# A change to a kernel

A Trainium2 kernel in Tile. Each change is traced through the code before it is run; then its result is given, and at the end why.

## The inputs

From the reference program:

~~~python
D_MODEL = 1024
BATCH = 1
SEQ = 128
DEPTH = 2
DEC_BATCH = 1
DEC_SEQ = 512
PAST_LEN = 128
GRID_W = 64
D_MIX = D_MODEL
A_HEADS = 4
A_QK = 64
A_V = 2 * A_QK
A_WIDTH = A_HEADS * A_V
B_HEADS = 4
B_DK = 64
B_DV = 64
B_WIDTH = B_HEADS * B_DV
B_QKV = B_HEADS * (2 * B_DK + B_DV)
C_HEADS = 4
C_DK = 64
C_DV = 64
C_KEYS = C_HEADS * C_DK
C_WIDTH = C_HEADS * C_DV
SHORT_CONV = 3
DELTA_CHUNK = 64
HGRN_CHUNK = 16
Q_BLOCK = 128
ROPE_BASE = 10000.0
D_FF = ((8 * D_MODEL // 3 + 255) // 256) * 256
ALPHA = (2 * DEPTH) ** 0.25
BETA_INIT = (8 * DEPTH) ** -0.25
LN_EPS = 1e-5
RMS_EPS = 1e-6
IN_SPLITS = (A_HEADS * 2 * A_QK, A_HEADS * 2 * A_QK, A_WIDTH,
             B_QKV, B_WIDTH, 2 * B_HEADS, 2 * B_HEADS,
             C_KEYS, 2 * C_KEYS, C_WIDTH, C_WIDTH)
D_IN = sum(IN_SPLITS)
kernel_name = 'hybrid_diff_delta_hgrn2_dit_step'
~~~

The reference program's inputs, by name, type and shape:

~~~text
x_prompt: float32 [1, 128, 1024]
x_sample: float32 [1, 512, 1024]
cache_attn_k: float32 [1, 2, 128, 4, 128]
cache_attn_v: float32 [1, 2, 128, 4, 128]
state_delta: float32 [1, 2, 2, 4, 64, 64]
state_hgrn: float32 [1, 2, 2, 4, 64, 64]
c: float32 [1, 1024]
c_ctx: float32 [1024]
w_mod: float32 [2, 1024, 6144]
b_mod: float32 [2, 6144]
w_in: float32 [2, 1024, 3856]
conv_w: float32 [2, 3, 768]
delta_a_log: float32 [2, 2, 4]
delta_dt_bias: float32 [2, 2, 4]
delta_norm: float32 [2, 64]
hgrn_lb: float32 [2, 2, 256]
hgrn_norm: float32 [2, 64]
diff_lambda: float32 [2, 4, 64]
diff_norm: float32 [2, 128]
w_out: float32 [2, 1024, 1024]
ln_g: float32 [2, 2, 1024]
ln_b: float32 [2, 2, 1024]
w_ffn_in: float32 [2, 1024, 5632]
w_ffn_out: float32 [2, 2816, 1024]
~~~

## The kernel

This version passes the check below. Parts that the changes do not touch are left out, as marked.

~~~python
import math
from contextlib import ExitStack
import numpy as np
import concourse.bass as bass
import concourse.tile as tile
from concourse import mybir
from concourse._compat import with_exitstack
F32 = mybir.dt.float32
F32R = mybir.dt.float32r
U8 = mybir.dt.uint8
AF = mybir.ActivationFunctionType
ALU = mybir.AluOpType
AX = mybir.AxisListType
PSUM = bass.MemoryType.PSUM
DRAM = bass.MemoryType.DRAM
P = 128
D = 1024
DEPTH = 2
NLAT = 512
NPRO = 128
NTOK = NLAT + NPRO
NT = NTOK // P
LT = NLAT // P
KT = D // P
DIN = 3856
DFF = 2816
NFF = DFF // P
AH = 4
ALPHA = (2 * DEPTH) ** 0.25
LN_EPS = 1e-5
RMS_EPS = 1e-6
GRID_W = 64
C_AQ, C_AK, C_AV, C_BQKV, C_BG, C_CQ, C_CF, C_CI = 0, 512, 1024, 1536, 2304, 2576, 2832, 3344
NB = 272
FF_PARTS = ((0, 8), (8, 16), (16, 22))
_CONST = {}
def _const_arrays():
    if _CONST:
        return _CONST["f"], _CONST["m"], _CONST["o"]
    r = np.arange(P)[:, None]
    t = np.arange(P)[None, :]
    same = (r // 64) == (t // 64)
    rc = r % 64
    tc = np.arange(64)[None, :]
    parts = {
        "ident": r == t,
# ... lines 47 to 67 left out
    d = np.arange(P) % 64
    pos = np.where((d < half)[:, None], (tok // GRID_W)[None, :], (tok % GRID_W)[None, :]).astype(np.float32)
    ang = pos * inv_freq[d % nf][:, None]
    sgn = np.where((d % half) < nf, -1.0, 1.0).astype(np.float32)[:, None]
    parts["cos"] = np.cos(ang)
    parts["sin"] = np.sin(ang) * sgn
    offs, cols, n = {}, [], 0
    for k, a in parts.items():
        a = np.ascontiguousarray(np.broadcast_to(a, (P, a.shape[1])).astype(np.float32))
        offs[k] = (n, n + a.shape[1])
        n += a.shape[1]
        cols.append(a)
    m = [((rc // (2 * b)) == (tc // (2 * b))) & ((rc // b) != (tc // b)) for b in (1, 2, 4, 8, 16, 32)]
    _CONST["f"] = np.concatenate(cols, 1)
# ... lines 82 to 92 left out
):
# ... lines 94 to 96 left out
    cp = ctx.enter_context(tc.tile_pool(name="cp", bufs=1, side="left"))
    praw = ctx.enter_context(tc.tile_pool(name="praw", bufs=3, side="left"))
    phl = ctx.enter_context(tc.tile_pool(name="phl", bufs=4, side="left"))
    dr = ctx.enter_context(tc.tile_pool(name="dr", bufs=1, space=DRAM))
    PS = {}
    def psum_phase(name, tags, alias):
        if PS:
            PS["cm"].__exit__(None, None, None)
            PS.clear()
        PS["cm"] = tc.tile_pool(name=f"ps_{name}", bufs=1, space=PSUM, reuse_waits="tile")
        PS["pool"] = PS["cm"].__enter__()
        PS["tags"] = tags
        PS["alias"] = alias
    def psB(cls, name):
        t = PS["alias"].get(cls, cls)
        banks, bufs = PS["tags"][t]
        assert banks == 2
        return PS["pool"].tile([P, 2, 512], F32, tag=f"ps_{t}", bufs=bufs, name=name)
    def psS(cls, name):
        t = PS["alias"].get(cls, cls)
        banks, bufs = PS["tags"][t]
        if banks == 2:
            return psB(cls, name)[:, 0, :]
        return PS["pool"].tile([P, 512], F32, tag=f"ps_{t}", bufs=bufs, name=name)
    psum_phase("init", {"B": (2, 2), "S": (1, 4)}, {"t": "B", "m": "S", "x": "S"})
    V, A, G, S = nc.vector, nc.scalar, nc.gpsimd, nc.sync
    def mm(out, lhsT, rhs, start=True, stop=True):
        nc.tensor.matmul(out, lhsT, rhs, start=start, stop=stop)
    def tt(eng, out, a, b, op):
        eng.tensor_tensor(out, a, b, op)
    def bc(ap, axis, n):
        a = ap.unsqueeze(axis)
        sh = list(a.shape)
        sh[axis] = n
        return a.to_broadcast(sh)
    loaded = {}
    def load_consts(pool, first, last):
        names = list(offs)
        names = names[names.index(first):names.index(last) + 1]
        a, b = offs[first][0], offs[last][1]
        t = pool.tile([P, b - a], F32, tag=f"c_{first}", name=f"c_{first}")
        S.dma_start(t, constf[:, a:b])
        for n in names:
            loaded[n] = t[:, offs[n][0] - a:offs[n][1] - a]
    def K(name):
        return loaded[name]
    load_consts(cp, "ident", "identc")
    hmask = cp.tile([P, 6 * 64], U8, name="hmask")
    hmf = cp.tile([P, 6 * 64], F32, tag="dl", name="hmf")
# ... lines 146 to 148 left out
    NR = 2 * 18 + 8 + 16
    prow = cp.tile([NR, P], F32, name="prow")
    for l in range(DEPTH):
        S.dma_start(prow[18 * l:18 * l + 18, :], conv_w[l].rearrange("t (b p) -> (t b) p", p=P))
    S.dma_start(prow[36:44, :], hgrn_lb.rearrange("d l (b p) -> (d l b) p", p=P))
    S.dma_start(prow[44:52, :], c.rearrange("o (k p) -> (o k) p", p=P))
    S.dma_start(prow[52:60, :], c_ctx.rearrange("(k p) -> k p", p=P))
    pcol = cp.tile([P, NR], F32, name="pcol")
    ps0 = psS("x", "ps_par")
    nc.tensor.transpose(ps0[:, :NR], prow, ident[:NR, :NR])
    V.tensor_copy(pcol, ps0[:, :NR])
    convc = pcol[:, 0:36].rearrange("p (l t b) -> p l t b", l=2, t=3)
    cm = cp.tile([P, KT, 32], F32, name="cm")
# ... lines 162 to 165 left out
    lbm = cp.tile([P, 2, 2], F32, name="lbm")
    lbe = cp.tile([P, 2, DEPTH, 2], F32, name="lbe")
    lbs = cp.tile([P, 2, 2], F32, name="lbs")
# ... lines 169 to 176 left out
    lbv = cp.tile([P, DEPTH, 2, 2], F32, name="lbv")
    lbi = cp.tile([P, DEPTH, 2, 2], F32, name="lbi")
    G.memset(lbv[:, 0], 0.0)
    for l in range(1, DEPTH):
        tt(V, lbv[:, l], lbe[:, :, 0, :], lbe[:, :, l, :], ALU.add)
        tt(V, lbv[:, l], lbv[:, l], lbe[:, :, 0, :], ALU.subtract)
    V.tensor_scalar(lbi, lbv, -1.0, 1.0, ALU.mult, ALU.add)
    nhalf = cp.tile([P, 8], F32, name="nhalf")
    G.memset(nhalf, -0.5)
    prm = []
    for l in range(DEPTH):
        d = {}
        lam_init = 0.8 - 0.6 * math.exp(-0.3 * l)
        dl = cp.tile([P, 2, 2, 64], F32, tag="dl", name=f"dl{l}")
        S.dma_start(dl.rearrange("p a b d -> p (a b d)"),
                    diff_lambda[l].rearrange("f d -> (f d)").partition_broadcast(P))
        pr = cp.tile([P, 2, 64], F32, tag="dlp", name=f"dlp{l}")
        tt(V, pr, dl[:, :, 0, :], dl[:, :, 1, :], ALU.mult)
        sm = cp.tile([P, 2], F32, tag="dls", name=f"dls{l}")
        V.tensor_reduce(sm, pr, axis=AX.X, op=ALU.add)
        A.activation(sm, sm, AF.Exp)
        d["nlam"] = cp.tile([P, 1], F32, name=f"nlam{l}")
        tt(V, d["nlam"], sm[:, 1:2], sm[:, 0:1], ALU.subtract)
        V.tensor_scalar_add(d["nlam"], d["nlam"], -lam_init)
        d["dn"] = cp.tile([P, P], F32, name=f"dn{l}")
        S.dma_start(d["dn"], diff_norm[l].partition_broadcast(P))
        V.tensor_scalar_mul(d["dn"], d["dn"], 1.0 - lam_init)
        for nm, src in (("bn", delta_norm), ("cn", hgrn_norm)):
            d[nm] = cp.tile([P, 64], F32, name=f"{nm}{l}")
            S.dma_start(d[nm], src[l].partition_broadcast(P))
        ga = cp.tile([P, 2, 2, 4], F32, tag="ga", name=f"ga{l}")
# ... lines 208 to 211 left out
        d["ea"] = cp.tile([P, 2, 2, 2], F32, name=f"ea{l}")
        d["dt"] = cp.tile([P, 2, 2, 2], F32, name=f"dt{l}")
# ... lines 214 to 216 left out
        V.tensor_scalar_mul(d["ea"], d["ea"], -1.0)
        prm.append(d)
    modrow = [dr.tile([2, 6 * D], F32, name=f"modrow{l}") for l in range(DEPTH)]
    xs1 = [dr.tile([NTOK, D], F32, name=f"xs_{l}") for l in range(DEPTH)]
    xs2 = [dr.tile([NTOK, D], F32, name=f"xf_{l}") for l in range(DEPTH - 1)]
    osc = [dr.tile([NTOK, D], F32, name=f"osc{l}") for l in range(DEPTH)]
    gsc = [dr.tile([NTOK, 512], F32, name=f"gsc{l}") for l in range(DEPTH)]
    vsc = [dr.tile([NTOK, 512], F32, name=f"vsc{l}") for l in range(DEPTH)]
    cqs = [dr.tile([256, NTOK], F32, name=f"cqs{l}") for l in range(DEPTH)]
    cfs = [dr.tile([512, NTOK], F32, name=f"cfs{l}") for l in range(DEPTH)]
    cis = [dr.tile([NTOK, 256], F32, name=f"cis{l}") for l in range(DEPTH)]
    qksc = [dr.tile([2, AH, P, NTOK], F32, name=f"qksc{l}") for l in range(DEPTH)]
    def xin(l, tau):
        if l > 0:
            return xs2[l - 1][tau * P:(tau + 1) * P, :]
        return x_sample[0, tau * P:(tau + 1) * P, :] if tau < LT else x_prompt[0]
    WB = [3]
    def raw_unit(src, kt, n):
        raw = praw.tile([P, 1024], F32, tag="raw", name="raw")
        rv = raw[:, :kt * n].rearrange("p (k n) -> p k n", k=kt)
        S.dma_start(rv, src)
        return raw, rv
    def unit(src, kt, n):
        raw, _ = raw_unit(src, kt, n)
        hl = phl.tile([P, 2, 1024], F32R, tag="hl", name="hl")
        A.copy(hl[:, 0, :kt * n], raw[:, :kt * n])
        tt(V, hl[:, 1, :kt * n], raw[:, :kt * n], hl[:, 0, :kt * n].bitcast(F32), ALU.subtract)
        return hl[:, :, :kt * n].rearrange("p x (k n) -> p x k n", k=kt)
    PASSES = ((0, 0), (0, 1), (1, 0))
    def gemm_T(u, xT, name):
        out = []
        for h in range(2):
            ps = psS("g", f"{name}_{h}")
            for k in range(KT):
                for i, (wi, xi) in enumerate(PASSES):
                    mm(ps[:, :320], u[:, wi, k, :], xT[:, xi, k, h * 320:(h + 1) * 320],
                       start=(k == 0 and i == 0), stop=(k == KT - 1 and i == 2))
            out.append(ps[:, :320])
        return out
    def gemm_N(ps, n, aT, tau, units, first=True, last=True):
        tot = sum(len(ks) for _, ks in units)
        j = 0
        for u, ks in units:
            for i, k in enumerate(ks):
                for q, (wi, xi) in enumerate(PASSES):
                    mm(ps[:, :n], aT[:, xi, k, tau * P:(tau + 1) * P], u[:, wi, i, :],
                       start=(first and j == 0 and q == 0), stop=(last and j == tot - 1 and q == 2))
                j += 1
    def colunit(w, c0, n=P):
        return unit(w[:, c0:c0 + n].rearrange("(k p) n -> p k n", p=P), KT, n)
    def rowunit(w, k0, nk, c0, n):
        return unit(w[k0 * P:(k0 + nk) * P, c0:c0 + n].rearrange("(k p) n -> p k n", p=P), nk, n)
    def modulation(l, chunks, pool, mtag=("ms", 2), btag=("bm", 2)):
        for j in chunks:
            ps = psS("m", f"psm{l}_{j}")
            for u in range(4):
                _, rv = raw_unit(w_mod[l][u * 256:(u + 1) * 256, j * 512:(j + 1) * 512]
                                 .rearrange("(k p) n -> p k n", p=P), 2, 512)
                for i in range(2):
                    k = 2 * u + i
                    g = 32 * (k % 4)
                    mm(ps[g:g + 32, :], cm[:, k, :], rv[:, i, :], start=(k < 4), stop=(k >= 4))
            ms = pool.tile([P, 512], F32, tag=mtag[0], bufs=mtag[1], name=f"ms{l}_{j}")
            A.copy(ms, ps)
            bm = pool.tile([2, 512], F32, tag=btag[0], bufs=btag[1], name=f"bm{l}_{j}")
            S.dma_start(bm, b_mod[l][j * 512:(j + 1) * 512].partition_broadcast(2))
            ps2 = psS("m", f"psn{l}_{j}")
            mm(ps2[:2, :], K("sel"), ms)
            tt(V, bm, ps2[:2, :], bm, ALU.add)
            S.dma_start(modrow[l][:, j * 512:(j + 1) * 512], bm)
            yield
    def rowload(pool, src, tag):
        t = pool.tile([P, D], F32, tag=tag, bufs=1, name=tag)
        S.dma_start(t, src.partition_broadcast(P))
        return t
    def modvec(l, i, j):
        return modrow[l][j, i * D:(i + 1) * D]
    def to_T(src, xT, tau, name):
        ps = psB("t", name)
        pv = ps.rearrange("p a (b t) -> p (a b) t", t=P)
        for k in range(KT):
            nc.tensor.transpose(pv[:, k, :], src[:, k * P:(k + 1) * P], ident)
        hi = xT[:, 0, :, tau * P:(tau + 1) * P]
        A.copy(hi, pv)
        tt(V, xT[:, 1, :, tau * P:(tau + 1) * P], pv, hi.bitcast(F32), ALU.subtract)
    def affine_rows(pool, l, si, mi, gsrc, bsrc):
        out = []
        for j in range(2):
            sc = rowload(pool, modvec(l, si, j), f"sc{j}")
            sh = rowload(pool, modvec(l, mi, j), f"sh{j}")
            V.tensor_scalar_add(sc, sc, 1.0)
            out.append([sc, sh])
        if gsrc is not None:
            for sc, sh in out:
                tmp = pool.tile([P, D], F32, tag="w4", bufs=WB[0], name="aft")
                tt(G, tmp, sc, bsrc, ALU.mult)
                tt(G, sh, sh, tmp, ALU.add)
                tt(G, sc, sc, gsrc, ALU.mult)
        return out
    def ln_finish(pool, r, st, g, b, dst, rows, xT, tau, name):
        mv = pool.tile([P, 2], F32, tag="mv", bufs=2, name=f"mv{name}")
        V.bn_aggr(mv, st)
        rs = pool.tile([P, 2], F32, tag="rs", bufs=2, name=f"rs{name}")
        V.tensor_scalar_add(rs[:, 0:1], mv[:, 1:2], LN_EPS)
        tt(G, rs[:, 0:1], rs[:, 0:1], nhalf[:, 0:1], ALU.pow)
        V.tensor_scalar(r, r, mv[:, 0:1], rs[:, 0:1], ALU.subtract, ALU.mult)
        if rows is not None:
            xm = pool.tile([P, D], F32, tag="w4", bufs=WB[0], name=f"xm{name}")
            tt(V, xm, r, rows[0], ALU.mult)
            tt(V, xm, xm, rows[1], ALU.add)
            to_T(xm, xT, tau, f"pt{name}")
        xo = pool.tile([P, D], F32, tag="w4", bufs=WB[0], name=f"xo{name}")
        tt(G, xo, r, g, ALU.mult)
        tt(G, xo, xo, b, ALU.add)
        S.dma_start(dst, xo)
    def pipelined(gens, width):
        todo, live = list(gens), []
        while todo or live:
            while todo and len(live) < width:
                live.append(todo.pop(0))
            for g in list(live):
                if next(g, 0) == 0:
                    live.remove(g)
                yield
    def hgrn_local(l, taus, hp, st, hqm):
        X = {}
        for tau in taus:
            tsl = slice(tau * P, (tau + 1) * P)
            n_ = f"{l}_{tau}"
            q = hp.tile([P, 4, P], F32, tag="hQ", bufs=NT, name=f"hq{n_}")
            f = hp.tile([P, 4, P], F32, tag="hf", bufs=NT, name=f"hf{n_}")
            v = hp.tile([P, 256], F32, tag="hv", bufs=NT, name=f"hv{n_}")
# ... lines 349 to 353 left out
            Kr = hp.tile([P, 4, P], F32, tag="hK", bufs=NT, name=f"hK{n_}")
            T = hp.tile([P, 4, P], F32, tag="hT", bufs=NT, name=f"hT{n_}")
            aD = hp.tile([P, 4, 64], F32, tag="haD", bufs=NT, name=f"haD{n_}")
            X[tau] = dict(q=q, f=f, v=v, Q=q, K=Kr, T=T, aD=aD, Tv=f, To=0)
        def diag(x, rhs, nm):
            ps = psS("h", nm)
            pv = ps[:, :256].rearrange("p (h t) -> p h t", t=64)
            for h in range(4):
                for c_ in range(2):
                    cs = slice(64 * c_, 64 * c_ + 64)
                    mm(pv[cs, h, :], x["K"][:, h, cs], rhs[:, h, cs])
            return pv
        for tau in taus:
            x = X[tau]
            V.tensor_scalar(x["K"], x["f"], -1.0, 1.0, ALU.mult, ALU.add)
            tt(V, x["aD"], diag(x, x["q"], f"ph0_{l}_{tau}"), bc(K("identc"), 1, 4), ALU.mult)
            tt(G, x["Q"], x["q"], x["f"], ALU.mult)
        yield
        for i, n in enumerate((1, 2, 4, 8, 16, 32, 64)):
            nb = P // (2 * n)
            for tau in taus:
                x = X[tau]
                Q, Kr, T, Tv = x["Q"], x["K"], x["T"], x["Tv"]
                def half(ap, d, u):
                    return ap[64 * d:64 * d + 64].rearrange("p h (b u n) -> p h b u n", u=2, n=n)[:, :, :, u, :]
# ... lines 379 to 384 left out
                else:
                    aT = hp.tile([P, 4, P], F32, tag="haT", bufs=NT, name=f"haT{l}_{tau}")
# ... lines 387 to 399 left out
                    def tb(u):
                        y = Tv[64 * d:64 * d + 64].rearrange("p h (b u) -> p h b u", u=2)[:, :, :, u]
                        return y.unsqueeze(3).to_broadcast([64, 4, nb, n])
# ... lines 403 to 409 left out
        for tau in taus:
# ... lines 411 to 416 left out
            kn = hp.tile([P, 4, P], F32, tag="hkn", bufs=1, name=f"hkn{n_}")
# ... lines 418 to 422 left out
            Ab = hp.tile([P, 4, 64], F32, tag="hA", bufs=NT, name=f"hA{n_}")
# ... lines 424 to 426 left out
    def head_norm_out(l, tau, o, gcol, pool, name):
        sq = pool.tile([P, 4, 64], F32, tag="hn_sq", bufs=2, name=f"sq{name}")
        tt(G, sq, o, o, ALU.mult)
        ss = pool.tile([P, 4], F32, tag="hn_ss", bufs=2, name=f"ss{name}")
        V.tensor_reduce(ss, sq, axis=AX.X, op=ALU.add)
        V.tensor_scalar(ss, ss, 1.0 / 64, RMS_EPS, ALU.mult, ALU.add)
        tt(G, ss, ss, nhalf[:, 0:4], ALU.pow)
        gt = pool.tile([P, 4, 64], F32, tag="hn_g", bufs=1, name=f"g{name}")
        S.dma_start(gt.rearrange("p h d -> p (h d)"), gsc[l][tau * P:(tau + 1) * P, gcol:gcol + 256])
        tt(V, o, o, bc(ss, 2, 64), ALU.mult)
        tt(G, o, o, gt, ALU.mult)
        S.dma_start(osc[l][tau * P:(tau + 1) * P, 512 + gcol:768 + gcol], o.rearrange("p h d -> p (h d)"))
    def hgrn(l, hp, hqm):
        st, Sst = {}, [hp.tile([P, 4, 64], F32, name=f"hS{l}_{t}") for t in range(LT)]
        for d in range(2):
            S.dma_start(Sst[0 if d == 0 else LT - 1][64 * d:64 * d + 64],
                        state_hgrn[0, l, d].rearrange("h k v -> k h v"))
        def out(tau):
            Q, _, _, aT, v = st[tau]
            ps = psS("h", f"pho{l}_{tau}")
            for h in range(4):
                hs = slice(h * 64, h * 64 + 64)
                if tau < LT:
                    mm(ps[:, hs], Q[:, h, :], Sst[tau][:, h, :], start=True, stop=False)
                mm(ps[:, hs], aT[:, h, :], v[:, hs], start=(tau == LT), stop=True)
            o = hp.tile([P, 4, 64], F32, tag="ho", bufs=1, name=f"ho{l}_{tau}")
            A.copy(o.rearrange("p h d -> p (h d)"), ps[:, :256])
            head_norm_out(l, tau, o, 256, hp, f"h{l}_{tau}")
        yield from hgrn_local(l, list(range(NT)), hp, st, hqm)
        for d in range(2):
            S.dma_start(new_state_hgrn[0, l, d].rearrange("h k v -> k h v"), st[LT][2][64 * d:64 * d + 64])
        out(LT)
        yield
        for i in range(LT - 1):
            for d in range(2):
                a = i if d == 0 else LT - 1 - i
                b = a + 1 if d == 0 else a - 1
                ds_ = slice(64 * d, 64 * d + 64)
                tt(V, Sst[b][ds_], Sst[a][ds_], bc(st[a][1][ds_], 2, 64), ALU.mult)
                tt(V, Sst[b][ds_], Sst[b][ds_], st[a][2][ds_], ALU.add)
        for tau in range(LT):
            out(tau)
            yield
    def delta_prep(l, cv, bb, dp):
        R = {}
        ps = psS("d1", f"pds{l}")
        for tau in range(NT):
            tsl = slice(tau * P, (tau + 1) * P)
            sq = dp.tile([P, 4, P], F32, tag="t2k", bufs=8, name=f"dsq{l}_{tau}")
# ... lines 476 to 478 left out
        rn = dp.tile([P, 2, NT, 2, 2], F32, name=f"rn{l}")
        for tau in range(NT):
# ... lines 481 to 483 left out
        nh = dp.tile([P, 2 * NT * 4], F32, name=f"nh{l}")
        G.memset(nh, -0.5)
        tt(G, rn.rearrange("p k t e a -> p (k t e a)"), rn.rearrange("p k t e a -> p (k t e a)"), nh, ALU.pow)
        rq8 = dp.tile([P, NT, 2, 2], F32, name=f"rq8{l}")
# ... lines 488 to 490 left out
        beta = dp.tile([P, NT, 8], F32, name=f"beta{l}")
        g = dp.tile([P, NT, 8], F32, name=f"dg{l}")
        t1 = dp.tile([P, NT, 8], F32, name=f"dt1{l}")
# ... lines 494 to 500 left out
        A.activation(t1, t1, AF.Ln, bias=1.0)
# ... lines 502 to 505 left out
        ps = psS("d1", f"pdc{l}")
# ... lines 507 to 515 left out
        ex = dp.tile([P, 4, NT, 8], F32, name=f"dex{l}")
        A.activation(ex.rearrange("p k t j -> p (k t j)"), ps[:, :4 * NT * 8], AF.Exp)
        R["eb"], R["ebl"] = ex[:, 0], ex[:, 1]
        gl = dp.tile([P, 2, NT, 4], F32, name=f"dgl{l}")
# ... lines 520 to 522 left out
        sM = dp.tile([P, NT, 8], F32, name=f"dsM{l}")
        sv = dp.tile([P, NT, 8], F32, name=f"dsv{l}")
        sk = dp.tile([P, NT, 8], F32, name=f"dsk{l}")
        for d in range(2):
            def v(x):
                return x.rearrange("p t (e d a) -> p t e d a", e=2, d=2)[:, :, :, d, :]
# ... lines 529 to 533 left out
    def delta_local(l, tau, cv, R, dp, st):
        tsl = slice(tau * P, (tau + 1) * P)
        n_ = f"{l}_{tau}"
        def t2k(name):
            return dp.tile([P, 2, 2, 2, 64], F32, tag="t2k", bufs=8, name=f"{name}{n_}")
        def flat(t):
            return t.rearrange("p e d a s -> p (e d a) s")
# ... lines 541 to 554 left out
        E, ET = expo
        ps = psB("d2", f"pdkq{n_}")
# ... lines 557 to 564 left out
        M = t2k("M")
        mi = K("minc").rearrange("p (d s) -> p d s", d=2)
        AT = st["AT"]
# ... lines 568 to 573 left out
        def masked(b, nm):
            mb = t2k(nm)
            for e in range(2):
                tt(G, mb[:, e], M[:, e], bc(lv[:, b], 2, 2), ALU.mult)
            return mb
        Z = masked(0, "Z")
        tt(V, flat(Z), K("identc").unsqueeze(1).to_broadcast([P, 8, 64]), flat(Z), ALU.subtract)
        X = t2k("X")
        V.transpose(X.rearrange("p e d a s -> p (e d a s)"), Z.rearrange("p e d a s -> p (e d a s)"))
        for b in range(1, 6):
# ... lines 584 to 590 left out
            Y = t2k(f"Y{b}")
# ... lines 592 to 600 left out
            if b < 5:
                Zn = t2k(f"Z{b}")
                V.transpose(Zn.rearrange("p e d a s -> p (e d a s)"), X.rearrange("p e d a s -> p (e d a s)"))
                Z = Zn
        ps = psS("d1", f"pdt{n_}")
# ... lines 606 to 609 left out
        vn = dp.tile([P, 2, 2, 64], F32, tag="dvn", bufs=2, name=f"dvn{n_}")
# ... lines 611 to 617 left out
        ps = psS("d1", f"pdu{n_}")
# ... lines 619 to 624 left out
        ps = psB("d2", f"pdw{n_}")
# ... lines 626 to 633 left out
    def delta_step(l, ns, Sin, Sout, R, st, dp, name):
        ps = psB("dc", f"pdc{name}")
# ... lines 636 to 648 left out
        kd = dp.tile([P, 2, 2, 64], F32, tag="dkd", bufs=2, name=f"dkd{name}")
        for d, (tau, c_, cs) in enumerate(where):
            eb = R["ebl"][cs, tau].rearrange("p (e d a) -> p e d a", e=2, d=2)[:, :, d, :]
            tt(G, kd[cs], st["kn"][cs, tau], bc(eb, 3, 64), ALU.mult)
        for d, (tau, c_, cs) in enumerate(where):
# ... lines 654 to 658 left out
        for d, (tau, c_, cs) in enumerate(where):
# ... lines 660 to 667 left out
    def delta_out(l, tau, cv, R, st, Sn, dp):
# ... lines 669 to 678 left out
        o = dp.tile([P, 2, 2, 64], F32, tag="do", bufs=2, name=f"do{n_}")
        ps = psB("d2", f"pdqs{n_}")
# ... lines 681 to 689 left out
        t = dp.tile([P, 2, 2, 2, 64], F32, tag="t2k", bufs=8, name=f"dqs{n_}")
# ... lines 691 to 696 left out
        oh = dp.tile([P, 4, 64], F32, tag="doh", bufs=1, name=f"doh{n_}")
# ... lines 698 to 700 left out
    def delta(l, cv, bb, dp):
        R = delta_prep(l, cv, bb, dp)
        st = {
            "AT": dp.tile([P, NT, 2, 2, 2, 64], F32, name=f"dAT{l}"),
            "u": dp.tile([P, NT, 2, 2, 2, 64], F32, name=f"du{l}"),
            "wT": dp.tile([P, NT, 4, P], F32, name=f"dwT{l}"),
            "kn": dp.tile([P, NT, 2, 2, 64], F32, name=f"dkn{l}"),
        }
        NCH = 2 * LT
        Ss = dp.tile([P, 2, NCH, 2, 64], F32, name=f"dSs{l}")
# ... lines 711 to 714 left out
        Sp = dp.tile([P, 2, 2, 2, 64], F32, name=f"dSp{l}")
        Sf = dp.tile([P, 2, 2, 64], F32, name=f"dSf{l}")
        G.memset(Sp, 0.0)
        done = set()
        def local(tau):
            yield from delta_local(l, tau, cv, R, dp, st)
            done.add(tau)
        def need(*taus):
            while not done.issuperset(taus):
                yield
        def out(tau):
            if tau < LT:
                delta_out(l, tau, cv, R, st, lambda n: Ss[:, :, n], dp)
            else:
                delta_out(l, tau, cv, R, st, lambda n: Sp[:, :, n - 2 * LT], dp)
# ... lines 730 to 752 left out
    def attn_tail(l, h, row0, ps_o, r, ap_, name):
        dn = prm[l]["dn"]
        sm = ap_.tile([P, 4], F32, tag="asm", bufs=4, name=f"asm{name}")
        junk = ap_.tile([P, P], F32, tag="ajk", bufs=1, name=f"ajk{name}")
        o = ap_.tile([P, P], F32, tag="ao", bufs=3, name=f"ao{name}")
        A.copy(o, ps_o)
        A.activation(junk, o, AF.Square, accum_out=sm[:, 0:1])
# ... lines 760 to 765 left out
    def softmax_pair(l, views, nk, ap_, name):
        nm = ap_.tile([P, 2], F32, tag="anm", bufs=4, name=f"anm{name}")
        r = ap_.tile([P, 2], F32, tag="ar", bufs=4, name=f"ar{name}")
        es = []
        for m in range(2):
            V.tensor_reduce(nm[:, m:m + 1], views[m], axis=AX.XY if len(views[m].shape) == 3 else AX.X,
                            op=ALU.max, negate=True)
            e = ap_.tile([P, NTOK], F32, tag="ae", bufs=5, name=f"ae{name}_{m}")
# ... lines 774 to 778 left out
        ri = ap_.tile([P, 3], F32, tag="ari", bufs=4, name=f"ari{name}")
# ... lines 780 to 783 left out
    def attention(l, h, ap_):
        n_ = f"{l}_{h}"
        qf = ap_.tile([P, NTOK], F32, tag="aqf", bufs=1, name=f"aqf{n_}")
        kf = ap_.tile([P, NTOK], F32, tag="akf", bufs=1, name=f"akf{n_}")
        S.dma_start(qf, qksc[l][0, h])
        S.dma_start(kf, qksc[l][1, h])
        vf = ap_.tile([P, NT + 1, P], F32, tag="avf", bufs=2, name=f"avf{n_}")
# ... lines 791 to 793 left out
        ck = ap_.tile([P, P], F32, tag="ack", bufs=1, name=f"ack{n_}")
        S.dma_start(ck, cache_attn_k[0, l, :, h, :])
        qh = ap_.tile([P, 2, NLAT], F32R, tag="aqh", bufs=2, name=f"aqh{n_}")
        kh = ap_.tile([P, 2, NTOK], F32R, tag="akh", bufs=2, name=f"akh{n_}")
        ps = psS("pt", f"pack{n_}")
        nc.tensor.transpose(ps[:, :P], ck, ident)
        nc.tensor.transpose(ps[:, P:2 * P], kf[:, NLAT:], ident)
        kp = ap_.tile([P, P], F32, tag="akp", bufs=1, name=f"akp{n_}")
        A.copy(kp, ps[:, P:2 * P])
        S.dma_start(new_attn_k[0, l, :, h, :], kp)
        A.copy(qh[:, 0], qf[:, :NLAT])
        tt(V, qh[:, 1], qf[:, :NLAT], qh[:, 0].bitcast(F32), ALU.subtract)
        A.copy(kh[:, 0, :NLAT], kf[:, :NLAT])
        A.copy(kh[:, 0, NLAT:], ps[:, :P])
        tt(V, kh[:, 1, :NLAT], kf[:, :NLAT], kh[:, 0, :NLAT].bitcast(F32), ALU.subtract)
        tt(V, kh[:, 1, NLAT:], ps[:, :P], kh[:, 0, NLAT:].bitcast(F32), ALU.subtract)
        for qt in range(LT):
            nn = f"{n_}_{qt}"
            views = []
            for m in range(2):
                ms = slice(64 * m, 64 * m + 64)
                ps = psB("as", f"pas{nn}_{m}")
                for i, (qi, ki) in enumerate(PASSES):
                    for hf in range(2):
                        mm(ps[:, hf, :320], qh[ms, qi, qt * P:(qt + 1) * P], kh[ms, ki, hf * 320:(hf + 1) * 320],
                           start=(i == 0), stop=(i == 2))
                views.append(ps[:, :, :320])
            p, ri = softmax_pair(l, views, NTOK, ap_, nn)
            pt = psS("pt", f"pat{nn}").rearrange("p (b t) -> p b t", t=P)
            po = psS("po", f"pao{nn}")
            for kt in range(LT):
                nc.tensor.transpose(pt[:, kt, :], p[:, kt * P:(kt + 1) * P], ident)
            nc.tensor.transpose(po[:, P:2 * P], p[:, LT * P:], ident)
            pT = ap_.tile([P, NT, P], F32, tag="apT", bufs=2, name=f"apT{nn}")
            A.copy(pT[:, :LT], pt)
            A.copy(pT[:, LT], po[:, P:2 * P])
            for kt in range(NT):
                mm(po[:, :P], pT[:, kt, :], vf[:, kt if kt < LT else NT],
                   start=(kt == 0), stop=(kt == NT - 1))
            attn_tail(l, h, qt * P, po[:, :P], ri[:, 0:1], ap_, nn)
            yield
        nn = f"{n_}_p"
        ps = psB("as", f"pas{nn}")
        for m in range(2):
            ms = slice(64 * m, 64 * m + 64)
            mm(ps[:, m, :P], qf[ms, NLAT:], kf[ms, NLAT:])
        p, ri = softmax_pair(l, [ps[:, 0, :P], ps[:, 1, :P]], P, ap_, nn)
        ps = psS("pt", f"pat{nn}")
        nc.tensor.transpose(ps[:, :P], p[:, :P], ident)
        pT = ap_.tile([P, NT, P], F32, tag="apT", bufs=2, name=f"apT{nn}")
        A.copy(pT[:, 0], ps[:, :P])
        po = psS("po", f"pao{nn}")
        mm(po[:, :P], pT[:, 0], vf[:, LT])
        attn_tail(l, h, NLAT, po[:, :P], ri[:, 0:1], ap_, nn)
    def pool(name, side):
        cm_ = tc.tile_pool(name=name, bufs=1, side=side, reuse_waits="tile")
        return cm_, cm_.__enter__()
    def close(cm_):
        cm_.__exit__(None, None, None)
    xTc, xTp = pool("xT_0", "left")
    xT = xTp.tile([P, 2, KT, NTOK], F32R, name="xT0")
    ic, ip = pool("init", "right")
    for _ in modulation(0, range(0, 4), ip):
        pass
    rows = affine_rows(ip, 0, 1, 0, None, None)
    for tau in range(NT):
        xt = ip.tile([P, D], F32, tag="xt", bufs=3, name=f"xt{tau}")
        S.dma_start(xt, xin(0, tau))
        xm = ip.tile([P, D], F32, tag="xmi", bufs=2, name=f"xmi{tau}")
        rw = rows[0 if tau < LT else 1]
        tt(V, xm, xt, rw[0], ALU.mult)
        tt(G, xm, xm, rw[1], ALU.add)
        to_T(xm, xT, tau, f"pti{tau}")
    close(ic)
    def halves(t):
        return t.rearrange("p (h t) -> p h t", h=2)
    def evac(z, ps, func, scale=1.0):
        for hf in range(2):
            A.activation(halves(z)[:, hf], ps[hf], func, scale=scale)
    def gate_out(l, src, nrm, tau, gcol, wp):
        gt = wp.tile([P, 4, 64], F32, tag="gt", bufs=1, name=f"gt{l}_{tau}_{gcol}")
        A.activation(gt.rearrange("p h d -> p (h d)"), src, AF.Silu)
        tt(G, gt, gt, bc(nrm, 1, 4), ALU.mult)
        S.dma_start(gsc[l][tau * P:(tau + 1) * P, gcol:gcol + 256], gt.rearrange("p h d -> p (h d)"))
    def proj_B(l, xT, cv, bb, wp):
        W = w_in[l]
        for i in range(6):
            ps = gemm_T(colunit(W, C_BQKV + i * P), xT, f"pbq{l}_{i}")
            cb = wp.tile([P, 644], F32, tag="cb", bufs=2, name=f"cb{l}_{i}")
            for z in (0, 513, 643):
                G.memset(cb[:, z:z + (2 if z == 513 else 1)], 0.0)
            A.copy(cb[:, 1:321], ps[0])
            A.copy(cb[:, 321:513], ps[1][:, :192])
            A.copy(cb[:, 515:643], ps[1][:, 192:])
            ca = wp.tile([P, 642], F32, tag="ca", bufs=2, name=f"ca{l}_{i}")
            G.tensor_scalar(ca, cb[:, 1:643], convc[:, l, 1, i:i + 1], None, ALU.mult)
            V.scalar_tensor_tensor(ca, cb[:, 0:642], convc[:, l, 0, i:i + 1], ca, ALU.mult, ALU.add)
            V.scalar_tensor_tensor(ca, cb[:, 2:644], convc[:, l, 2, i:i + 1], ca, ALU.mult, ALU.add)
            A.activation(cv[:, i, :NLAT], ca[:, :NLAT], AF.Silu)
            A.activation(cv[:, i, NLAT:], ca[:, 514:642], AF.Silu)
        us = [(rowunit(W, k0, nk, C_BG, NB), list(range(k0, k0 + nk))) for k0, nk in ((0, 3), (3, 3), (6, 2))]
        for tau in range(NT):
            ps = psS("n", f"pbg{l}_{tau}")
            gemm_N(ps, NB, xT, tau, us)
            gate_out(l, ps[:, :256], prm[l]["bn"], tau, 0, wp)
            for kd in range(2):
                V.tensor_copy(bb[:, tau, kd].rearrange("p (e d a) -> p e d a", e=2, d=2),
                              ps[:, 256 + 8 * kd:264 + 8 * kd].rearrange("p (d a e) -> p e d a", d=2, e=2))
    def proj_C(l, xT, wp):
        W = w_in[l]
        for i in range(4):
            ps = gemm_T(colunit(W, C_CF + i * P), xT, f"pcf{l}_{i}")
            d_, a_ = i // 2, i % 2
            z = wp.tile([P, NTOK], F32, tag="cb", bufs=2, name=f"cf{l}_{i}")
            evac(z, ps, AF.Sigmoid)
            V.tensor_scalar(z, z, lbi[:, l, d_, a_:a_ + 1], lbv[:, l, d_, a_:a_ + 1], ALU.mult, ALU.add)
            S.dma_start(cfs[l][i * P:(i + 1) * P, :], z)
            yield
        for i in range(2):
            ps = gemm_T(colunit(W, C_CQ + i * P), xT, f"pcq{l}_{i}")
            z = wp.tile([P, NTOK], F32, tag="cb", bufs=2, name=f"cq{l}_{i}")
# ... lines 915 to 917 left out
        us = [(rowunit(W, 2 * i, 2, C_CI, 512), [2 * i, 2 * i + 1]) for i in range(4)]
        for tau in range(NT):
            ps = psS("n", f"pci{l}_{tau}")
            gemm_N(ps, 512, xT, tau, us)
            z = wp.tile([P, 256], F32, tag="ca", bufs=2, name=f"ci{l}_{tau}")
# ... lines 923 to 926 left out
    def proj_A(l, xT, wp):
        W = w_in[l]
        us = [(rowunit(W, 2 * i, 2, C_AV, 512), [2 * i, 2 * i + 1]) for i in range(4)]
        for tau in range(NT):
            ps = psS("n", f"pav{l}_{tau}")
            gemm_N(ps, 512, xT, tau, us)
            avt = wp.tile([P, 512], F32, tag="ca", bufs=2, name=f"avt{l}_{tau}")
# ... lines 934 to 940 left out
        for h in range(AH):
            for qk, c0, sc in ((0, C_AQ, 0.125), (1, C_AK, 1.0)):
                ps = gemm_T(colunit(W, c0 + h * P), xT, f"paq{l}_{h}_{qk}")
                z = wp.tile([P, NTOK], F32, tag="cb", bufs=2, name=f"az{l}_{h}_{qk}")
                evac(z, ps, AF.Copy, sc)
                zs = wp.tile([P, NLAT], F32, tag="ca", bufs=2, name=f"azs{l}_{h}_{qk}")
                V.stream_shuffle(zs, z[:, :NLAT], swap)
                tt(G, zs, zs, sinT, ALU.mult)
                tt(V, z[:, :NLAT], z[:, :NLAT], cosT, ALU.mult)
                tt(V, z[:, :NLAT], z[:, :NLAT], zs, ALU.add)
                S.dma_start(qksc[l][qk, h], z)
                yield
    def run(*gens):
        gens = list(gens)
        while gens:
            for g in list(gens):
                for _ in range(g[1]):
                    if next(g[0], 0) == 0:
                        gens.remove(g)
                        break
    for l in range(DEPTH):
        dc, dp = pool(f"D{l}", "right")
        cv = dp.tile([P, 6, NTOK], F32, name=f"cv{l}")
        bb = dp.tile([P, NT, 2, 8], F32, name=f"bb{l}")
        load_consts(dp, "le", "sin")
        psum_phase(f"M0{l}", {"g": (1, 4), "n": (1, 4)}, {})
        proj_B(l, xT, cv, bb, dp)
        def mods():
            yield from modulation(l, range(4, 12), dp, ("cb", 2), ("ca", 2))
            if l + 1 < DEPTH:
                yield from modulation(l + 1, range(0, 4), dp, ("cb", 2), ("ca", 2))
        def proj_AC():
            yield from proj_A(l, xT, dp)
            yield from proj_C(l, xT, dp)
        psum_phase(f"M1{l}", {"g": (1, 2), "d1": (1, 2), "d2": (2, 1), "dc": (2, 1)}, {"n": "g", "m": "g"})
        loc, chn = delta(l, cv, bb, dp)
        run((loc, 2), (chn, 1), (proj_AC(), 1),
            (mods(), 1))
        close(dc)
        close(xTc)
        hc, hp = pool(f"H{l}", "right")
        hqm = [[hp.tile([P, 4, P], F32, name=f"hqm{l}_{i}_{j}") for j in range(2)] for i in range(6)]
        for t_ in hqm:
            G.memset(t_[0], 0.0)
            G.memset(t_[1], 0.0)
        tc_, ap_ = pool(f"T{l}", "left")
        def attn():
            for h in range(AH):
                yield from attention(l, h, ap_)
        psum_phase(f"M2{l}", {"as": (2, 2), "pt": (1, 1), "po": (1, 1), "h": (1, 2)}, {})
        run((hgrn(l, hp, hqm), 1), (attn(), 2))
        close(tc_)
        close(hc)
        psum_phase(f"M3{l}", {"n": (1, 4), "t": (2, 2)}, {})
        x2c, x2p = pool(f"x2_{l}", "left")
        xT2 = x2p.tile([P, 2, KT, NTOK], F32R, name=f"xT2_{l}")
        oc, op_ = pool(f"o{l}", "right")
        oT = op_.tile([P, 2, KT, NTOK], F32R, name=f"oT{l}")
        lc, lp = pool(f"L{l}", "left")
        WB[0] = 3
        for tau in range(NT):
            on = lp.tile([P, D], F32, tag="w4", bufs=WB[0], name=f"on{l}_{tau}")
            S.dma_start(on, osc[l][tau * P:(tau + 1) * P, :])
            to_T(on, oT, tau, f"pto{l}_{tau}")
        lg, lb_ = rowload(lp, ln_g[l, 0], "lg"), rowload(lp, ln_b[l, 0], "lb")
        rows = affine_rows(lp, l, 4, 3, lg, lb_)
        r = [None] * NT
        st = [None] * NT
        def residual(ps, gate, x, rt, nh, stt):
            cs = slice(nh * 512, (nh + 1) * 512)
            tmp = lp.tile([P, 512], F32, tag="rt", bufs=2, name="rt")
            tt(V, tmp, ps, gate, ALU.mult)
            V.scalar_tensor_tensor(rt[:, cs], x[:, cs], ALPHA, tmp, ALU.mult, ALU.add)
            if stt is not None:
                V.bn_stats(stt[:, nh, :], rt[:, cs])
        for nh in range(2):
            gm = []
            for j in range(2):
                g_ = lp.tile([P, 512], F32, tag=f"gm{j}", bufs=1, name=f"gm{l}_{nh}_{j}")
                S.dma_start(g_, modrow[l][j, 2 * D + nh * 512:2 * D + nh * 512 + 512].partition_broadcast(P))
                gm.append(g_)
            us = [(rowunit(w_out[l], 2 * i, 2, nh * 512, 512), [2 * i, 2 * i + 1]) for i in range(4)]
            for tau in range(NT):
                if nh == 0:
                    r[tau] = lp.tile([P, D], F32, tag="r", bufs=NT, name=f"r{l}_{tau}")
                    st[tau] = lp.tile([P, 2, 6], F32, tag="st", bufs=NT, name=f"st{l}_{tau}")
                    S.dma_start(r[tau], xin(l, tau))
                ps = psS("n", f"pop{l}_{nh}_{tau}")
                gemm_N(ps, 512, oT, tau, us)
                j = 0 if tau < LT else 1
                residual(ps, gm[j], r[tau], r[tau], nh, st[tau])
                if nh == 1:
                    ln_finish(lp, r[tau], st[tau], lg, lb_, xs1[l][tau * P:(tau + 1) * P, :], rows[j], xT2, tau,
                              f"a{l}_{tau}")
        close(lc)
        close(oc)
        psum_phase(f"F{l}", {"g": (1, 4), "n": (1, 2), "t": (2, 1)}, {})
        fc, fp = pool(f"F{l}", "right")
        h_ = fp.tile([P, 2, 8, NTOK], F32R, name=f"h{l}")
        rF = [fp.tile([P, D], F32, tag="rF", bufs=NT, name=f"rF{l}_{t}") for t in range(NT)]
        stF = [fp.tile([P, 2, 6], F32, tag="stF", bufs=NT, name=f"stF{l}_{t}") for t in range(NT)]
        Wi, Wo = w_ffn_in[l], w_ffn_out[l]
        xTc2 = None
        for part, (f0, f1) in enumerate(FF_PARTS):
            nk = f1 - f0
            last = part == len(FF_PARTS) - 1
            if part == 0:
                for t in range(NT):
                    S.dma_start(rF[t], xs1[l][t * P:(t + 1) * P, :])
            for f in range(f0, f1):
                ps = gemm_T(colunit(Wi, f * P), xT2, f"pfg{l}_{f}")
                sg = fp.tile([P, NTOK], F32, tag="sg", bufs=2, name=f"sg{l}_{f}")
                evac(sg, ps, AF.Silu)
                ps = gemm_T(colunit(Wi, DFF + f * P), xT2, f"pfu{l}_{f}")
                for hf in range(2):
                    tt(V, halves(sg)[:, hf], halves(sg)[:, hf], ps[hf], ALU.mult)
                A.copy(h_[:, 0, f - f0, :], sg)
                tt(V, h_[:, 1, f - f0, :], sg, h_[:, 0, f - f0, :].bitcast(F32), ALU.subtract)
            if last:
                close(x2c)
                if l + 1 < DEPTH:
                    xTc2, xTp2 = pool(f"xT_{l + 1}", "left")
                    xTn = xTp2.tile([P, 2, KT, NTOK], F32R, name=f"xT{l + 1}")
                lc, lp = pool(f"M{l}", "left")
                WB[0] = 2 if l + 1 < DEPTH else 3
                lg, lb_ = rowload(lp, ln_g[l, 1], "lg"), rowload(lp, ln_b[l, 1], "lb")
                if l + 1 < DEPTH:
                    rows = affine_rows(lp, l + 1, 1, 0, lg, lb_)
            for nh in range(2):
                us = []
                for k0 in range(0, nk, 2):
                    us.append((rowunit(Wo, f0 + k0, 2, nh * 512, 512), [k0, k0 + 1]))
                cs = slice(nh * 512, (nh + 1) * 512)
                gf = []
                for j in range(2):
                    g_ = fp.tile([P, 512], F32, tag=f"gf{j}", bufs=1, name=f"gf{l}_{part}_{nh}_{j}")
                    S.dma_start(g_, modrow[l][j, 5 * D + nh * 512:5 * D + nh * 512 + 512].partition_broadcast(P))
                    gf.append(g_)
                for tau in range(NT):
                    j = 0 if tau < LT else 1
                    ps = psS("n", f"pfo{l}_{part}_{nh}_{tau}")
                    gemm_N(ps, 512, h_, tau, us)
                    tmp = fp.tile([P, 512], F32, tag="ft", bufs=1, name="ft")
                    tt(V, tmp, ps, gf[j], ALU.mult)
                    if part == 0:
                        V.scalar_tensor_tensor(rF[tau][:, cs], rF[tau][:, cs], ALPHA, tmp, ALU.mult, ALU.add)
                    else:
                        tt(V if last else G, rF[tau][:, cs], rF[tau][:, cs], tmp, ALU.add)
                    if last:
                        V.bn_stats(stF[tau][:, nh, :], rF[tau][:, cs])
                        if nh == 1:
                            if l + 1 < DEPTH:
                                dst = xs2[l][tau * P:(tau + 1) * P, :]
                            else:
                                dst = y_sample[0, tau * P:(tau + 1) * P, :] if tau < LT else y_prompt[0]
                            ln_finish(lp, rF[tau], stF[tau], lg, lb_, dst,
                                      rows[j] if l + 1 < DEPTH else None, xTn if l + 1 < DEPTH else None, tau,
                                      f"f{l}_{tau}")
        close(lc)
        close(fc)
        if l + 1 < DEPTH:
            xTc, xT = xTc2, xTn
    PS["cm"].__exit__(None, None, None)
_INS = ['x_prompt', 'x_sample', 'cache_attn_k', 'cache_attn_v', 'state_delta', 'state_hgrn', 'c', 'c_ctx',
        'w_mod', 'b_mod', 'w_in', 'conv_w', 'delta_a_log', 'delta_dt_bias', 'delta_norm', 'hgrn_lb', 'hgrn_norm',
        'diff_lambda', 'diff_norm', 'w_out', 'ln_g', 'ln_b', 'w_ffn_in', 'w_ffn_out']
_OUTS = [((1, 128, 1024), 'float32'), ((1, 512, 1024), 'float32'), ((1, 2, 128, 4, 128), 'float32'),
         ((1, 2, 128, 4, 128), 'float32'), ((1, 2, 2, 4, 64, 64), 'float32'), ((1, 2, 2, 4, 64, 64), 'float32')]
def kernel(**inputs):
# ... lines 1110 to 1116 left out
    for name, a in ins.items():
        a = np.ascontiguousarray(a)
        arrays[f"in_{name}_dram"] = a
        args.append(nc.dram_tensor(f"in_{name}_dram", a.shape, mybir.dt.from_np(a.dtype), kind="ExternalInput").ap())
    for i, (shape, dtype) in enumerate(_OUTS):
        dt = mybir.dt.from_np(np.dtype(dtype))
        args.append(nc.dram_tensor(f"out_{i}_dram", shape, dt, kind="ExternalOutput").ap())
    with _tile.TileContext(nc, schedule_with_timeline_sim=True) as tc:
        tile_trunk(tc, *args)
    r = _run(nc, [arrays], core_ids=[0])
    return tuple(r.results[0][f"out_{i}_dram"] for i in range(len(_OUTS)))
~~~

## The check

Each version is built for the chip and then run in the instruction-level simulator with its race detector on. The run must end, and the outputs must be finite and agree with the reference within bounds. A version can fail by a data race, a semaphore race, a deadlock, NaN or inf, wrong values, a read of memory that it has not written, or a refusal by the build. The simulator fills memory that was never written with NaN and refuses most reads of bytes that still belong to an earlier tile. Tile gives a tile its slot at its first write; tiles of one tag take their slots in the order in which the code first writes them, while other ready work may be reordered; a deadlock over slots is found when the kernel is built.

## Change 1, to the kernel above

~~~diff
--- before.py
+++ after.py
@@ -97,6 +97,7 @@
     cp = ctx.enter_context(tc.tile_pool(name="cp", bufs=1, side="left"))
     praw = ctx.enter_context(tc.tile_pool(name="praw", bufs=3, side="left"))
     phl = ctx.enter_context(tc.tile_pool(name="phl", bufs=4, side="left"))
+    HL = {"seq": [phl], "i": 0}
     dr = ctx.enter_context(tc.tile_pool(name="dr", bufs=1, space=DRAM))
     PS = {}
     def psum_phase(name, tags, alias):
@@ -238,21 +239,25 @@
         return raw, rv
     def unit(src, kt, n):
         raw, _ = raw_unit(src, kt, n)
-        hl = phl.tile([P, 2, 1024], F32R, tag="hl", name="hl")
+        HL["i"] += 1
+        hl = HL["seq"][HL["i"] % len(HL["seq"])].tile([P, 2, 1024], F32R, tag="hl", bufs=4, name="hl")
         A.copy(hl[:, 0, :kt * n], raw[:, :kt * n])
         tt(V, hl[:, 1, :kt * n], raw[:, :kt * n], hl[:, 0, :kt * n].bitcast(F32), ALU.subtract)
         return hl[:, :, :kt * n].rearrange("p x (k n) -> p x k n", k=kt)
     PASSES = ((0, 0), (0, 1), (1, 0))
+    def gemm_Ts(us, xT, name):
+        out = [[] for _ in us]
+        for h in range(2):
+            for j, u in enumerate(us):
+                ps = psS("g", f"{name}_{j}_{h}")
+                for k in range(KT):
+                    for i, (wi, xi) in enumerate(PASSES):
+                        mm(ps[:, :320], u[:, wi, k, :], xT[:, xi, k, h * 320:(h + 1) * 320],
+                           start=(k == 0 and i == 0), stop=(k == KT - 1 and i == 2))
+                out[j].append(ps[:, :320])
+        return out
     def gemm_T(u, xT, name):
-        out = []
-        for h in range(2):
-            ps = psS("g", f"{name}_{h}")
-            for k in range(KT):
-                for i, (wi, xi) in enumerate(PASSES):
-                    mm(ps[:, :320], u[:, wi, k, :], xT[:, xi, k, h * 320:(h + 1) * 320],
-                       start=(k == 0 and i == 0), stop=(k == KT - 1 and i == 2))
-            out.append(ps[:, :320])
-        return out
+        return gemm_Ts([u], xT, name)[0]
     def gemm_N(ps, n, aT, tau, units, first=True, last=True):
         tot = sum(len(ks) for _, ks in units)
         j = 0
@@ -319,14 +324,15 @@
         rs = pool.tile([P, 2], F32, tag="rs", bufs=2, name=f"rs{name}")
         V.tensor_scalar_add(rs[:, 0:1], mv[:, 1:2], LN_EPS)
         tt(G, rs[:, 0:1], rs[:, 0:1], nhalf[:, 0:1], ALU.pow)
-        V.tensor_scalar(r, r, mv[:, 0:1], rs[:, 0:1], ALU.subtract, ALU.mult)
         if rows is not None:
             xm = pool.tile([P, D], F32, tag="w4", bufs=WB[0], name=f"xm{name}")
-            tt(V, xm, r, rows[0], ALU.mult)
-            tt(V, xm, xm, rows[1], ALU.add)
+            V.scalar_tensor_tensor(xm, r, mv[:, 0:1], rows[0], ALU.subtract, ALU.mult)
+            V.scalar_tensor_tensor(xm, xm, rs[:, 0:1], rows[1], ALU.mult, ALU.add)
             to_T(xm, xT, tau, f"pt{name}")
+        V.scalar_tensor_tensor(rs[:, 1:2], mv[:, 0:1], -1.0, rs[:, 0:1], ALU.mult, ALU.mult)
         xo = pool.tile([P, D], F32, tag="w4", bufs=WB[0], name=f"xo{name}")
-        tt(G, xo, r, g, ALU.mult)
+        A.activation(xo, r, AF.Identity, scale=rs[:, 0:1], bias=rs[:, 1:2])
+        tt(G, xo, xo, g, ALU.mult)
         tt(G, xo, xo, b, ALU.add)
         S.dma_start(dst, xo)
     def pipelined(gens, width):
@@ -850,7 +856,7 @@
         return cm_, cm_.__enter__()
     def close(cm_):
         cm_.__exit__(None, None, None)
-    xTc, xTp = pool("xT_0", "left")
+    xTc, xTp = pool("xT_0", "right")
     xT = xTp.tile([P, 2, KT, NTOK], F32R, name="xT0")
     ic, ip = pool("init", "right")
     for _ in modulation(0, range(0, 4), ip):
@@ -991,21 +997,23 @@
         run((hgrn(l, hp, hqm), 1), (attn(), 2))
         close(tc_)
         close(hc)
-        psum_phase(f"M3{l}", {"n": (1, 4), "t": (2, 2)}, {})
-        x2c, x2p = pool(f"x2_{l}", "left")
-        xT2 = x2p.tile([P, 2, KT, NTOK], F32R, name=f"xT2_{l}")
-        oc, op_ = pool(f"o{l}", "right")
-        oT = op_.tile([P, 2, KT, NTOK], F32R, name=f"oT{l}")
+        psum_phase(f"M3{l}", {"t": (2, 2), "n": (1, 4)}, {})
+        xTc, xTp = pool(f"xT_{l + 1}", "right")
+        xT = xTp.tile([P, 2, KT, NTOK], F32R, name=f"xT{l + 1}")
+        hx, hxp = pool(f"hx{l}", "left")
+        HL["seq"].append(hxp)
         lc, lp = pool(f"L{l}", "left")
         WB[0] = 3
+        r, st = [], []
         for tau in range(NT):
-            on = lp.tile([P, D], F32, tag="w4", bufs=WB[0], name=f"on{l}_{tau}")
+            r.append(lp.tile([P, D], F32, tag="r", bufs=NT, name=f"r{l}_{tau}"))
+            st.append(lp.tile([P, 2, 6], F32, tag="st", bufs=NT, name=f"st{l}_{tau}"))
+        for tau in range(NT):
+            on = lp.tile([P, D], F32, tag="on", bufs=3, name=f"on{l}_{tau}")
             S.dma_start(on, osc[l][tau * P:(tau + 1) * P, :])
-            to_T(on, oT, tau, f"pto{l}_{tau}")
+            to_T(on, xT, tau, f"pto{l}_{tau}")
         lg, lb_ = rowload(lp, ln_g[l, 0], "lg"), rowload(lp, ln_b[l, 0], "lb")
         rows = affine_rows(lp, l, 4, 3, lg, lb_)
-        r = [None] * NT
-        st = [None] * NT
         def residual(ps, gate, x, rt, nh, stt):
             cs = slice(nh * 512, (nh + 1) * 512)
             tmp = lp.tile([P, 512], F32, tag="rt", bufs=2, name="rt")
@@ -1022,25 +1030,21 @@
             us = [(rowunit(w_out[l], 2 * i, 2, nh * 512, 512), [2 * i, 2 * i + 1]) for i in range(4)]
             for tau in range(NT):
                 if nh == 0:
-                    r[tau] = lp.tile([P, D], F32, tag="r", bufs=NT, name=f"r{l}_{tau}")
-                    st[tau] = lp.tile([P, 2, 6], F32, tag="st", bufs=NT, name=f"st{l}_{tau}")
                     S.dma_start(r[tau], xin(l, tau))
                 ps = psS("n", f"pop{l}_{nh}_{tau}")
-                gemm_N(ps, 512, oT, tau, us)
+                gemm_N(ps, 512, xT, tau, us)
                 j = 0 if tau < LT else 1
                 residual(ps, gm[j], r[tau], r[tau], nh, st[tau])
                 if nh == 1:
-                    ln_finish(lp, r[tau], st[tau], lg, lb_, xs1[l][tau * P:(tau + 1) * P, :], rows[j], xT2, tau,
+                    ln_finish(lp, r[tau], st[tau], lg, lb_, xs1[l][tau * P:(tau + 1) * P, :], rows[j], xT, tau,
                               f"a{l}_{tau}")
         close(lc)
-        close(oc)
-        psum_phase(f"F{l}", {"g": (1, 4), "n": (1, 2), "t": (2, 1)}, {})
+        psum_phase(f"F{l}", {"g": (1, 6), "t": (2, 1)}, {"n": "g"})
         fc, fp = pool(f"F{l}", "right")
         h_ = fp.tile([P, 2, 8, NTOK], F32R, name=f"h{l}")
         rF = [fp.tile([P, D], F32, tag="rF", bufs=NT, name=f"rF{l}_{t}") for t in range(NT)]
         stF = [fp.tile([P, 2, 6], F32, tag="stF", bufs=NT, name=f"stF{l}_{t}") for t in range(NT)]
         Wi, Wo = w_ffn_in[l], w_ffn_out[l]
-        xTc2 = None
         for part, (f0, f1) in enumerate(FF_PARTS):
             nk = f1 - f0
             last = part == len(FF_PARTS) - 1
@@ -1048,19 +1052,16 @@
                 for t in range(NT):
                     S.dma_start(rF[t], xs1[l][t * P:(t + 1) * P, :])
             for f in range(f0, f1):
-                ps = gemm_T(colunit(Wi, f * P), xT2, f"pfg{l}_{f}")
+                pg, pu = gemm_Ts([colunit(Wi, f * P), colunit(Wi, DFF + f * P)], xT, f"pf{l}_{f}")
                 sg = fp.tile([P, NTOK], F32, tag="sg", bufs=2, name=f"sg{l}_{f}")
-                evac(sg, ps, AF.Silu)
-                ps = gemm_T(colunit(Wi, DFF + f * P), xT2, f"pfu{l}_{f}")
+                evac(sg, pg, AF.Silu)
                 for hf in range(2):
-                    tt(V, halves(sg)[:, hf], halves(sg)[:, hf], ps[hf], ALU.mult)
+                    tt(V, halves(sg)[:, hf], halves(sg)[:, hf], pu[hf], ALU.mult)
                 A.copy(h_[:, 0, f - f0, :], sg)
                 tt(V, h_[:, 1, f - f0, :], sg, h_[:, 0, f - f0, :].bitcast(F32), ALU.subtract)
             if last:
-                close(x2c)
-                if l + 1 < DEPTH:
-                    xTc2, xTp2 = pool(f"xT_{l + 1}", "left")
-                    xTn = xTp2.tile([P, 2, KT, NTOK], F32R, name=f"xT{l + 1}")
+                HL["seq"].pop()
+                close(hx)
                 lc, lp = pool(f"M{l}", "left")
                 WB[0] = 2 if l + 1 < DEPTH else 3
                 lg, lb_ = rowload(lp, ln_g[l, 1], "lg"), rowload(lp, ln_b[l, 1], "lb")
@@ -1094,12 +1095,11 @@
                             else:
                                 dst = y_sample[0, tau * P:(tau + 1) * P, :] if tau < LT else y_prompt[0]
                             ln_finish(lp, rF[tau], stF[tau], lg, lb_, dst,
-                                      rows[j] if l + 1 < DEPTH else None, xTn if l + 1 < DEPTH else None, tau,
+                                      rows[j] if l + 1 < DEPTH else None, xT, tau,
                                       f"f{l}_{tau}")
         close(lc)
         close(fc)
-        if l + 1 < DEPTH:
-            xTc, xT = xTc2, xTn
+    close(xTc)
     PS["cm"].__exit__(None, None, None)
 _INS = ['x_prompt', 'x_sample', 'cache_attn_k', 'cache_attn_v', 'state_delta', 'state_hgrn', 'c', 'c_ctx',
         'w_mod', 'b_mod', 'w_in', 'conv_w', 'delta_a_log', 'delta_dt_bias', 'delta_norm', 'hgrn_lb', 'hgrn_norm',
~~~

### Trace

**Step 1. The diff in order.**
- `HL = {"seq": [phl], "i": 0}` is a host-side rotation list.
- `unit` takes tag `hl` from a pool in `HL["seq"]`, with `bufs=4` explicit.
- `gemm_Ts` runs several units half by half on PSUM tag `g`; `gemm_T` wraps it.
- `ln_finish` leaves `r` unnormalised, forms `xm` with two fused VectorE ops, writes `rs[:, 1:2]`, and forms `xo` on ScalarE.
- Pool `xT_0` moves to the right side.
- M3: one right tile `xT` replaces `oT` and `xT2`; left pool `hx` is new; `on` gets its own tag; the `r` and `st` tiles are made earlier.
- F: PSUM becomes `g` 6 and `t` (2,1), with `n` aliased to `g`. Gate and up projections share a `gemm_Ts` call. `hx` closes in the last part, and `ln_finish` writes `xT`.
- The end: `close(xTc)` after the loop.

**Step 2. Do pools close in stack order?** The right side opens `xT_0`, then `init`, which closes. Layer 0 opens `D0`, closes it by `close(dc)`, then runs `close(xTc)`: last in, first out. `H0` opens and closes. `xT_1` opens, then `F0`; `close(fc)` removes `F0` and `xT_1` stays. Layer 1 puts `D1` above it and closes both. `xT_2` and `F1` follow, and the last `close(xTc)` removes `xT_2`. The left side holds `cp, praw, phl`, then `T0` opened and closed, then `hx0, L0`; `close(lc)` removes `L0`, `close(hx)` removes `hx0`, then `M0` opens and closes. Names carry `l`, so `xT_1` and `xT_2` are distinct. The order holds on both sides.

**Step 3. Does one tile `xT` lose data when it serves as `oT` and as the next operand?** First trip, nh=0, tau=0: `gemm_N(ps, 512, xT, tau, us)` reads columns 0..127 only, by `tau * P:(tau + 1) * P`. No `ln_finish` runs at nh=0, so nothing writes `xT`. At nh=1, tau=0: columns 0..127 are read for the last time, `residual` finishes the row, and `to_T(xm, xT, 0, ...)` overwrites columns 0..127. At tau=2 the reads are 256..383, untouched by the writes for tau 0 and 1. At tau=4 they are 512..639. The write also depends on `xm`, which comes from the `ps` of that same gemm, so the overwrite follows the read by data too, besides the tracked write-after-read.

**Step 4. The same question in the last FFN part.** `gemm_Ts(..., xT, ...)` for f=16..21 precedes the `nh` loop and reads all 640 columns. The `gemm_N` calls there read `h_`, not `xT`. `ln_finish` at nh=1 then writes `xT`. Each `rF` value it consumes depends on `h_`, and so on all six f trips. No read of old content remains. For l=1 `rows` is None, so `to_T` is skipped. Layer 1's `proj_B` reads `xT`, fully written for tau 0..4. `proj_AC` captures `xT` by name, but `run` exhausts it before the rebinding in M3.

**Step 5. The algebra of `ln_finish`.** Old: r' = (r−m)·s, xm = r'·row0 + row1, xo = r'·g + b. New xm: `(r subtract mv) mult rows[0]`, then `(xm mult rs) add rows[1]`, giving (r−m)·row0·s + row1. Equal. `rs[:, 1:2]` = (m·−1)·s, and ScalarE's func(scale·in + bias) gives s·r − m·s = r'. Then times g, plus b. Equal. Does anything read the normalised `r` later? `r[tau]` and `rF[tau]` are not used after their `ln_finish`, and `rF` is reloaded from `xs1`, which `xo` fills.

**Step 6. Legality and first writers there.** `rs` is already `[P, 2]`, so column 1 exists, and VectorE writes it before ScalarE reads it. `rs[:, 0:1]` is written by VectorE, then by GpSimd `pow`, then read by VectorE and ScalarE; Tile derives those waits from the accesses. The Trainium skill's ScalarE page allows scale and bias as [128,1] pointer operands, and identity is among the cheap functions present in every set. All operands start at partition 0 in SBUF, so no two inputs start in different quadrants. The immediate −1.0 sits where `ALPHA` sits elsewhere.

**Step 7. Slots of `w4` with `WB[0] = 2`.** Layer 0, pool M: `aft` twice, then xm0, xo0, xm1, xo1 in code order. xm0 is freed by its eight transposes, xo0 by its DMA store. xo0's first writer is the ScalarE activation, needing only `r` and `rs`. xm1 waits for a slot from xm0 or xo0; xo1 waits for the next slot freed. No later tile is needed to free an earlier one. In M3 `on` no longer draws on `w4`; five `on` tiles use 3 slots and free by transposes into `t`.

**Step 8. The `hl` rotation.** Outside M3 and F the list has one entry, and `i % 1` is 0: the old pool. With two entries parity alternates. M3's four live `us` units land 2 and 2; the nh=1 set takes the other 2 and 2 of the 4+4 slots. Each FFN trip takes one from each pool. Parts 0 and 1 have nk=8, so four `Wo` units split 2 and 2. In part 2, after `pop()`, nk=6 gives three units per nh from `phl`'s 4 slots: the second set's later units wait for matmuls of the first, already earlier in code. `r` in M3 has 5 slots for 5 tiles, first written by DMA at nh=0.

**Step 9. PSUM.** M3: 2·2 + 4 = 8 banks. F: 6 + 2 = 8. `gemm_Ts` with two units holds four `g` tiles in order (gate h0, up h0, gate h1, up h1) within 6. Gate tiles free on `evac`, up tiles on the multiplies; neither needs a fifth. In M1 `g` is 2, and the single-unit call takes 2 as before. `psS("n")` resolves through the alias to a one-bank tag. Each tile has its own bank, and each group starts with `start` at k=0, i=0. `out[j]` receives h0 then h1, matching `pg[hf]`.

**Step 10. Space in M3, which grows.** `praw` 12,288, `phl` 32,768, `hx` 32,768, `xT` 40,960: 118,784. Pool L: `r` 20,480, `on` 12,288, `w4` 12,288, `lg`/`lb` 8,192, `sc`/`sh` 16,384, `rt` 4,096, `gm` 4,096, small tiles about 450: near 78,270. Sum near 197,060. Against about 212,990 usable, roughly 15,900 remains for `cp`. The visible `cp` tiles add up to about 6,750; the constants `ident` to `identc` have left-out widths, with about 9,100 bytes for them. The total cannot be closed exactly, but `ident` and `identc` need 768 bytes and the wide `cos`/`sin` arrays load into `dp`.

**Step 11. Space in F.** Before the last part: 118,784 plus `h_` 40,960, `rF` 20,480, `sg` 5,120, `gf` 4,096, `ft` 2,048, small: about 191,800, less than M3. In the last part `hx`'s 32,768 gives way to M: for l=0 8,192 + 16,384 + 8,192 = 32,768, about equal. The D phase is the same total with `xT` on the other side.

**Step 12. Left-out code.** The bodies of the delta, HGRN and attention helpers are partly left out; the diff touches none of them.

**Step 13. Weighing.** No certain fault was met. The riskiest new access is `to_T` overwriting `xT` while it is still the output-projection operand; the column slice in `gemm_N` and the `nh == 1` guard close it. What remains open is the M3 space sum through the unseen constants, and an unseen slot cycle. The forecast is a pass.

Verdict before the run: it passes the check (chance of passing: 83 in 100).

### Result

The version passed the check.

## Why change 1 passed

A near version deadlocked:

~~~text
DeadlockException: Deadlock detected!
Tile hl_6672 (needed by I-6673, InstTensorCopy from kernel.py::244) is waiting for a slot of tag 'hl' (without tag= or offset=, a tile's tag is its name) of pool 'hx0' (bufs=1); all of that tag's slots are held by hl_6662.
Tile raw_7143 (needed by I-7144, InstDMACopy from kernel.py::238) is waiting for a slot of tag 'raw' (without tag= or offset=, a tile's tag is its name) of pool 'praw' (bufs=3); all of that tag's slots are held by raw_6670, raw_6834, raw_6844.
Tile gm0_1_0_6825 (needed by I-6826, InstDMACopy from kernel.py::1028) is waiting for a slot of tag 'gm0' of pool 'L0' (bufs=1); all of that tag's slots are held by gm0_0_0_6651.
[cut]
~~~

From that version to this one:

~~~diff
--- before.py
+++ after.py
@@ -241,5 +241,5 @@
         raw, _ = raw_unit(src, kt, n)
         HL["i"] += 1
-        hl = HL["seq"][HL["i"] % len(HL["seq"])].tile([P, 2, 1024], F32R, tag="hl", name="hl")
+        hl = HL["seq"][HL["i"] % len(HL["seq"])].tile([P, 2, 1024], F32R, tag="hl", bufs=4, name="hl")
         A.copy(hl[:, 0, :kt * n], raw[:, :kt * n])
         tt(V, hl[:, 1, :kt * n], raw[:, :kt * n], hl[:, 0, :kt * n].bitcast(F32), ALU.subtract)
~~~

The likeliest place to break was slot supply for the split weights. `pool` opens every pool with `bufs=1`, so `hx0` gives tag `hl` one slot unless the tile call says otherwise. In the output projection `us` builds four units; `HL["seq"]` alternates, so two land in `hxp`. The first `gemm_N` walks all four units for tau 0, and each unit stays live until tau 4.

With one slot, the second `hx0` unit cannot be written until the first is released. The first is released only after matmuls that need the second. The near version, lacking `bufs=4`, shows this: `hl_6672` waits in pool `hx0` (bufs=1), held by `hl_6662`. Both ids lie between `gm0_0_0_6651` and `gm0_1_0_6825`, so they likely belong to the nh=0 units. The waits on `raw` and `gm0` likely follow: raw buffers wait for `hl`, and the nh=1 gate waits for unfinished residuals.

The passing line, `tag="hl", bufs=4`, gives `hx0` four slots for two live units per nh. The rule (slots per tag, a tile waits for release) comes from the message; the need for two at once comes from the code. `phl` had `bufs=4` already, so the kernel before the change was safe. Such a deadlock yields no program, so nothing would reach a chip.

The trace in hindsight. The forecast was right. Step 8 decided it: four units land "2 and 2", and "4+4 slots" is right only because of the explicit `bufs=4`. The step did not say that `pool` defaults to `bufs=1`, and step 13 named the `xT` overwrite as the riskiest access instead. One loose phrase: step 9, "Each tile has its own bank"; no two tiles share a bank, but the `t` tiles from `psB` take two banks each, and the totals of 8 stand. The pass settles the open space sum of step 10, which rested on left-out constant widths, and the slot-cycle doubt of step 13 for this build. It settles nothing about the chip.

To carry over. When a rotating tile moves into a second pool, check that pool's own `bufs` for the tag against how many of its tiles one matmul group needs live together.
